# A change to a kernel

A Trainium2 kernel in Tile. Each change is traced through the code before it is run; then its result is given, and at the end why.

## The inputs

From the reference program:

~~~python
D_MODEL = 1024
BATCH = 1
SEQ = 256
DEPTH = 1
MIX_WIDTH = D_MODEL
M_HEADS = 4
M_HEAD_DIM = (MIX_WIDTH // 2) // M_HEADS
M_WIDTH = M_HEADS * M_HEAD_DIM
CONV_WIDTH = 4
CHUNK = 64
D_HEADS = 4
D_HEAD_DIM = (MIX_WIDTH // 2) // (2 * D_HEADS)
D_WIDTH = D_HEADS * 2 * D_HEAD_DIM
Q_BLOCK = 128
P_HEADS = 8
N_KEYS = 128
N_EXPERTS = N_KEYS * N_KEYS
P_TOPK = 16
P_QUERY_DIM = 256
P_HALF = P_QUERY_DIM // 2
TOKEN_BLOCK = 128
EPS = 1e-6
NEG = -1e30
N_HEADS = 8
HEAD_DIM = 64
ATTN_WIDTH = N_HEADS * HEAD_DIM
IDX_HEADS = 8
IDX_DIM = 64
TOPK_MAX = 256
CONV_CH = 512
CONV_WIDTH_2 = 31
D_FF = -(-8 * D_MODEL // (3 * 256)) * 256
N_MOD = 6
_drawn_inputs = setup_inputs
def setup_inputs(seed=0):
    out = dict(first_inputs(seed))
    for name, value in second_inputs(seed + 1).items():
        if name != "x":
            out[name + "_2"] = value
    return out
def setup_inputs(seed=0):
    import zlib
    import numpy as np
    out = dict(_drawn_inputs(seed))
    spreads = {}
    factors = {'norm1_g': 8.0,
     'conv_b': 8.0,
     'mlstm_norm_g': 8.0,
     'lambda_k1': 4.907,
     'lambda_q2': 5.778,
     'lambda_k2': 7.214,
     'diff_norm_g': 8.0,
     'norm2_g': 8.0,
     'peer_sub_keys': 2.794,
     'peer_u': 3.217,
     'peer_v': 2.68,
     'norm_mix_g_2': 4.287,
     'b_dw_2': 8.0,
     'conv_ln_g_2': 24.161,
     'conv_ln_b_2': 25.595,
     'norm_ffn_g_2': 8.0,
     'norm_final_g_2': 7.75}
    for name, (base, spread) in spreads.items():
        noise = np.random.default_rng([zlib.crc32(name.encode()), seed]).standard_normal(out[name].shape)
        drawn = base * np.exp(spread * noise) if base else spread * noise
        out[name] = __import__('jax').numpy.asarray(drawn.astype(out[name].dtype))
    for name, factor in factors.items():
        out[name] = (out[name] * factor).astype(out[name].dtype)
    return out
~~~

## The kernel

This version passes the check below. Parts that the changes do not touch are left out, as marked.

~~~python
import math
from collections import deque
from contextlib import ExitStack
import numpy as np
import concourse.bass as bass
import concourse.bacc as bacc
import concourse.tile as tile
from concourse import mybir
from concourse._compat import with_exitstack
from concourse.bass_utils import run_bass_kernel_spmd as _run
F32 = mybir.dt.float32
F32R = mybir.dt.float32r
BF = mybir.dt.bfloat16
F16 = mybir.dt.float16
U32 = mybir.dt.uint32
I32 = mybir.dt.int32
AF = mybir.ActivationFunctionType
OP = mybir.AluOpType
AX = mybir.AxisListType
PSUM = bass.MemoryType.PSUM
DRAM = bass.MemoryType.DRAM
T = 256
D = 1024
C = D // 128
EPS = 1e-6
LAM_INIT = 0.8 - 0.6 * math.exp(0.0)
MASKED = -1e30
TAKEN = -3e38
NB = 128
NPRE = 68
UTOP = 2
UKEEP = 7
TG = 16
OG = 8
RC = 16
RW = 8
GI = 8
LOADS = 9
SPLITS = 4
GSCALE = 32768.0
FA = 4
CT = "422666666664664654564455666677675764"
DE = (4, 6)
SC = (("s", "s", "a3"), ("s", "s", "a3", "a0", "a1"))
CH = "00001001221103110111101002120011"
FW = 2
PA = 7
HP = "0000001000000000100000000000000001000000"
SMALL = {}
# ... lines 50 to 56 left out
NSMALL = _o
class Kx:
    def __init__(self, ctx, tc, a, order):
        self.tc, self.nc, self.a, self.order = tc, tc.nc, a, order
        p = lambda **kw: ctx.enter_context(tc.tile_pool(**kw))
# ... lines 62 to 73 left out
        self.hi_dve = {k for k, f in zip(order, HP) if f == "1"}
        self.tasks, self.chores = [], deque()
        self.side_cycle, self.side_i = ("s",), 0
    def load(self, n, u):
        if (n, u) in self.seen:
            return
        d = self.a[n]
        u0 = u - u % 2
        k = min(2, d.shape[0] - u0)
        t = self.wraw.tile([128, 2, 1024], F32, name="raw")
        self.nc.sync.dma_start(t[:, :k], d[u0:u0 + k].rearrange("u p f -> p u f"))
        for i in range(k):
            self.raw[n, u0 + i] = t[:, i]
            self.seen.add((n, u0 + i))
    def fill(self, hi=None, lo=None):
        o = self.order
        while self.nload < min(len(o), self.pos + LOADS) and (hi is None or self.pos):
            self.load(*o[self.nload])
            self.nload += 1
        while self.nhi < min(len(o), self.pos + SPLITS + 1 if hi is None else hi):
            k = o[self.nhi]
            t = self.whip.tile([128, 1024], F32R, name="whi")
            if k in self.hi_dve:
                self.nc.vector.tensor_copy(t, self.raw[k])
            else:
                self.nc.scalar.copy(t, self.raw[k])
            self.ready[k] = t
            self.nhi += 1
        while self.nlo < min(len(o), self.pos + SPLITS if lo is None else lo):
            k = o[self.nlo]
            t = self.wlop.tile([128, 1024], F32R, name="wlo")
# ... lines 105 to 109 left out
    def w(self, n, u, fill=True):
        assert self.order[self.pos] == (n, u), (self.order[self.pos], n, u)
        if fill:
            self.fill()
        self.pos += 1
        return self.ready.pop((n, u))
    def tick(self, chores=1):
        for g in list(self.tasks):
            if next(g, self) is self:
                self.tasks.remove(g)
        for _ in range(chores):
            if self.chores:
                self.chores.popleft()()
    def drain(self):
        while self.tasks:
            self.tick(0)
    def main(self):
        return self.mainp.tile([128, 512], F32, name="m")
    def side(self):
        t = self.side_cycle[self.side_i % len(self.side_cycle)]
        self.side_i += 1
        if t == "s":
            return self.sidep.tile([128, 512], F32, name="s")
        return self.accp.tile([128, 512], F32, name=t)
    def bank(self, i):
        return self.accp.tile([128, 512], F32, name=f"a{i}")
    def sm(self, name):
        a, b = SMALL[name]
        return self.small[:, a:b]
    def mm3(self, out, w, x, start, stop):
        mm = self.nc.tensor.matmul
        kw = dict(skip_group_check=True)
        mm(out, w[0], x[0], start=start, stop=False, **kw)
        mm(out, w[0], x[1], start=False, stop=False, **kw)
        mm(out, w[1], x[0], start=False, stop=stop, **kw)
    def chunk(self, w, x, out, nk=8, off=0):
        for k in range(nk):
            s = slice(off + k * 128, off + (k + 1) * 128)
            self.mm3(out, (w[0][:, s], w[1][:, s]), (x[0][:, k], x[1][:, k]), k == 0, k == nk - 1)
    def unit(self, n, u, x):
        w = self.w(n, u)
        p = self.main()[:, :T]
        self.chunk(w, x, p)
        return p
    def units(self, n, u, x, get, fill=True):
        ws = [self.w(n, u, fill), self.w(n, u + 1, False)]
        ps = [get(i)[:, :T] for i in range(2)]
        for k in range(8):
            for w, p in zip(ws, ps):
                s = slice(k * 128, (k + 1) * 128)
                self.mm3(p, (w[0][:, s], w[1][:, s]), (x[0][:, k], x[1][:, k]), k == 0, k == 7)
        return ps
# ... lines 162 to 171 left out
        def step(n):
            if ahead:
                s = slice(n * 128, (n + 1) * 128)
                for w, p in zip(ws, outs):
                    self.mm3(p[:, :T + 2], (w[0][:, s], w[1][:, s]), (hi[:, n], lo[:, n]), n == 0, n == 7)
# ... lines 177 to 206 left out
    def settle_raw(self, i, rstd, t, scale=1.0):
        nc, p = self.nc, self.outs[i]
        b = self.normp.tile([128, 1], F32, name="stb", bufs=6)
        nc.vector.tensor_scalar(b, p[:, T:T + 1], scale, None, op0=OP.mult)
        nc.vector.tensor_tensor(t, p[:, :T], rstd, op=OP.mult)
        return t, b
    def settle(self, i, rstd, out, func=AF.Identity, scale=1.0):
        t, b = self.settle_raw(i, rstd, out, scale)
        self.nc.scalar.activation(t, t, func, bias=b, scale=scale)
    def kunit(self, n, u, x, banks, first, last):
        w = self.w(n, u)
        for i in range(8):
            s = slice(i * 128, (i + 1) * 128)
            self.mm3(banks[i // 2][:, (i % 2) * T:(i % 2 + 1) * T], (w[0][:, s], w[1][:, s]), x,
                     first and i % 2 == 0, last)
    def kpair(self, units, xs, banks, first, last):
        ws = [self.w(n, u, i == 0) for i, (n, u) in enumerate(units)]
        for b in range(4):
            for w, x, f, l in zip(ws, xs, (first, False), (False, last)):
                for i in (2 * b, 2 * b + 1):
                    s = slice(i * 128, (i + 1) * 128)
                    self.mm3(banks[b][:, (i % 2) * T:(i % 2 + 1) * T], (w[0][:, s], w[1][:, s]), x,
                             f and i % 2 == 0, l)
    def split(self, hi, lo, src):
        self.nc.scalar.copy(hi, src)
        self.nc.vector.tensor_tensor(lo, src, hi.bitcast(F32), op=OP.subtract)
    def rsqrt_start(self, v, shape, pool, eps=EPS):
        nc = self.nc
        y = pool.tile(shape, F32, name="rs_y")
        t = pool.tile(shape, F32, name="rs_t", bufs=1)
        nc.scalar.activation(t, v, AF.Ln, bias=self.eps[:shape[0]] if eps else 0.0)
        nc.scalar.activation(y, t, AF.Exp, scale=-0.5)
        return v, y, t, eps
    def rsqrt_end(self, r):
        nc = self.nc
        v, y, t, eps = r
        nc.vector.scalar_tensor_tensor(t, v, eps, y, op0=OP.add, op1=OP.mult)
        nc.vector.scalar_tensor_tensor(t, t, -0.5, y, op0=OP.mult, op1=OP.mult)
        nc.vector.scalar_tensor_tensor(y, t, 1.5, y, op0=OP.add, op1=OP.mult)
        return y
    def rsqrt(self, v, shape, pool, eps=EPS):
        return self.rsqrt_end(self.rsqrt_start(v, shape, pool, eps))
    def row_rstd(self, v, table, eps=EPS):
        r = self.rsqrt_start(v, [128, T], self.normp, eps)
        self.nc.scalar.preload_act_table_set(table)
        return self.rsqrt_end(r)
    def mean_sq(self, ps, x, c, n, pool, mat=None, scale=1.0):
        sq = pool.tile([128, T], F32, name="sq", tag="sq")
        self.nc.scalar.activation(sq, x, AF.Square, scale=scale)
        self.nc.tensor.matmul(ps, self.mean_d if mat is None else mat, sq, start=c == 0, stop=c == n - 1)
    def modulated(self, rstd, gain, shift):
        nc = self.nc
        hi, lo = self.pair()
        ts = []
        self.fill(self.pos + 3, self.nlo)
        for c in range(9):
            if c < 8:
                t = self.normp.tile([128, T], F32, name="mdt", bufs=2)
# ... lines 265 to 274 left out
    def pair(self):
        return [self.normp.tile([128, 8, T], F32R, name=n) for n in ("hi", "lo")]
    def lnexp(self):
        self.nc.scalar.preload_act_table_set("natural_log_exp_and_others")
    def top16(self, groups):
        v = self.nc.vector
        for s, w, val, idx in groups:
            v.max(val[:, 0:8], s)
        for s, w, val, idx in groups:
            v.max_index(idx[:, 0:8], val[:, 0:8], s)
        for s, w, val, idx in groups:
            v.match_replace(w, val[:, 0:8], s, TAKEN)
        for s, w, val, idx in groups:
            v.max(val[:, 8:16], w)
        for s, w, val, idx in groups:
            v.max_index(idx[:, 8:16], val[:, 8:16], w)
    def mod_chunk(self, i, u, w, pool):
        junk = pool.tile([128, 1024], BF, name="junk", bufs=1)
        self.nc.vector.scalar_tensor_tensor(junk, w, 0.5, self.silu_c[i], op0=OP.mult, op1=OP.mult,
                                            accum_out=self.mod[i][:, u:u + 1])
    def mod_chores(self, seq, pool, ahead, queue, first=None):
        raw = {}
        def load(j, queue=queue):
            if j < len(seq):
                i, u = seq[j]
                raw[j] = pool.tile([128, 1024], F32, name="mraw", tag="mraw", bufs=ahead)
                queue.dma_start(raw[j], self.c_rows(i) if u is None else self.a[("ada_w", "w_ada")[i]][u])
        def one(j):
            i, u = seq[j]
            if u is None:
                self.silu_c[i] = pool.tile([128, D], F32, name="silu", bufs=1)
                self.silu_vec(i, raw.pop(j))
            else:
                self.mod_chunk(i, u, raw.pop(j), pool)
            load(j + ahead)
# ... lines 310 to 312 left out
    def mod_bias(self, i, c0, c1):
        m = self.mod[i]
        b = self.sm("ada_b" if i == 0 else "b_ada")
        self.nc.vector.tensor_tensor(m[:, c0:c1], m[:, c0:c1], b[:, c0:c1], op=OP.add)
    def make_gain(self, j, scale, g):
        o = self.gain[:, 8 * j:8 * j + 8]
        self.nc.vector.scalar_tensor_tensor(o, scale, 1.0, g, op0=OP.add, op1=OP.mult)
        return o
    def c_rows(self, i):
        c = self.a[("c", "c_2")[i]]
        return bass.AP(tensor=c.tensor, offset=c.offset, ap=[[0, 128], [1, D]])
    def silu_vec(self, i, c):
        nc, t = self.nc, self.silu_c[i]
        nc.scalar.activation(t, c, AF.Tanh, scale=0.5)
        nc.vector.scalar_tensor_tensor(t, t, 1.0, c, op0=OP.add, op1=OP.mult)
    def setup(self):
        nc, a, const = self.nc, self.a, self.const
        self.eps = const.tile([128, 1], F32, name="eps")
        nc.vector.memset(self.eps, EPS)
        self.one = const.tile([128, 1], F32, name="one")
        nc.vector.memset(self.one, 1.0)
        self.mean_d = const.tile([128, 128], F32, name="mean_d")
        nc.vector.memset(self.mean_d, 1.0 / D)
        self.gain = const.tile([128, 32], F32, name="gain")
        self.mean_c = const.tile([128, 128], F32, name="mean_c")
        nc.vector.memset(self.mean_c, 1.0 / 512)
        io = const.tile([128, 128], F32, name="io")
        nc.gpsimd.iota(io, pattern=[[1, 128]], base=0, channel_multiplier=-1, allow_small_or_imprecise_dtypes=True)
        self.ident = const.tile([128, 128], F32, name="ident")
        nc.vector.tensor_scalar(self.ident, io, 0.0, None, op0=OP.is_equal)
        self.cmask = const.tile([128, 128], F32, name="cmask")
        nc.vector.tensor_scalar(self.cmask, io, 0.0, MASKED, op0=OP.is_gt, op1=OP.mult)
    def setup_rows(self, pool):
        nc = self.nc
        self.rowone = pool.tile([128, 4, 4], F32, name="rowone")
        nc.vector.memset(self.rowone, 0.0)
        self.rowmean = pool.tile([128, 4, 4], F32, name="rowmean")
# ... lines 350 to 353 left out
        self.sel = pool.tile([4, 4, 128], F32, name="sel")
# ... lines 355 to 357 left out
        self.zrow = pool.tile([4, T], F32, name="zrow")
        nc.vector.memset(self.zrow, 0.0)
        self.orow = pool.tile([4, T], F32, name="orow")
        nc.vector.memset(self.orow, 1.0)
    def token_major(self, n, x, dst, chores, each=None):
        ps = [self.bank(0), self.bank(1)]
        for u in range(4):
            w = self.w(n, u)
            for i in range(2):
                k = 2 * u + i
                for tt in range(2):
                    s = slice(tt * 128, (tt + 1) * 128)
                    m = slice(i * 512, (i + 1) * 512)
                    self.mm3(ps[tt], (x[0][:, k, s], x[1][:, k, s]), (w[0][:, m], w[1][:, m]), k == 0, k == 7)
                if each:
                    each(k)
            if u < 3:
                self.tick(next(chores))
        for tt in range(2):
            self.nc.scalar.copy(dst[:, tt], ps[tt])
        self.tick(next(chores))
    def block1_mix(self):
        nc, tc, a = self.nc, self.tc, self.a
        self.mod = [self.const.tile([128, 48], F32, name=f"mod{i}") for i in range(2)]
        mt = self.mod[0]
        with ExitStack() as ctx:
            big = ctx.enter_context(tc.tile_pool(name="b1", bufs=1))
            tmp = ctx.enter_context(tc.tile_pool(name="b1t", bufs=2))
# ... lines 386 to 388 left out
            craw = tmp.tile([128, D], F32, name="mraw", bufs=2)
            nc.sync.dma_start(craw, self.c_rows(0))
            self.silu_c[0] = tmp.tile([128, D], F32, name="silu", bufs=1)
# ... lines 392 to 394 left out
            held = [big.tile([128, 8, T + 2], F32, name=f"hold{j}") for j in range(4)]
            hold = [t.rearrange("p k t -> p (k t)")[:, :2048].rearrange("p (u f) -> p u f", u=2) for t in held]
            wg = big.tile([128, 8, 36], F32, name="wgate")
            lq = big.tile([128, 4, 64], F32, name="lq")
            def sc_load(j):
                t = self.wraw.tile([128, 2, 1024], F32, name="raw")
                nc.sync.dma_start(t, pair(8 + 2 * j))
                return t
# ... lines 403 to 431 left out
            xs = big.tile([128, 8, T], F32, name="xs", tag="yhi")
            wgh = big.tile([128, 8, 36], F32R, name="wgate_h")
            wgl = big.tile([128, 8, 36], F32R, name="wgate_l")
            self.split(wgh, wgl, wg)
            def scaled(j):
                for c in range(2 * j, min(2 * j + 2, 8)):
                    nc.vector.scalar_tensor_tensor(xs[:, c], self.x[:, c], gn[:, c:c + 1], rstd,
                                                   op0=OP.mult, op1=OP.mult)
# ... lines 440 to 458 left out
            R = lambda n: big.tile([4, T], F32, name=n)
# ... lines 460 to 462 left out
            acol = big.tile([128, 2, 4], F32, name="acol")
            gr = self.side()
            def gate(k):
                self.mm3(gr[:36, :T], (wgh[:, k], wgl[:, k]), (hi[:, k], lo[:, k]), k == 0, k == 7)
            def gates():
# ... lines 468 to 485 left out
                nc.vector.tensor_copy(acol, p[:, :8].rearrange("p (s h) -> p s h", s=2))
            self.token_major("w_mv", h, vm, iter([0] * 4), gate)
            self.chores.extend(self.mod_chores([(0, u) for u in range(16, 40)], tmp, 2, nc.sync))
            self.tasks.append(gates())
            self.tick(0)
            qk = [heads(hold[1][:, i]) for i in range(2)]
            cw, cb = self.sm("conv_w"), self.sm("conv_b")
            nT, so = (heads(hold[2][:, i]) for i in range(2))
            yhi = big.tile([128, 8, T], F32R, name="yhi", tag="yhi")
            ylo = big.tile([128, 8, T], F32R, name="ylo")
            rden = self.bank(2)
            def conv(p, ch, dst):
                ac = tmp.tile([128, T], F32, name="cacc", bufs=2)
                nc.scalar.activation(ac, p, AF.Identity, scale=cw[:, ch * 4 + 3:ch * 4 + 4], bias=cb[:, ch:ch + 1])
                for d in range(1, 4):
                    nc.vector.scalar_tensor_tensor(ac[:, d:], p[:, :T - d], cw[:, ch * 4 + 3 - d:ch * 4 + 4 - d],
                                                   ac[:, d:], op0=OP.mult, op1=OP.add)
                yield
                th = tmp.tile([128, T], F32, name="cth")
                nc.scalar.activation(th, ac, AF.Tanh, scale=0.5)
                yield
                nc.vector.scalar_tensor_tensor(dst, th, 1.0, ac, op0=OP.add, op1=OP.mult)
            def mlstm(hd):
# ... lines 509 to 514 left out
                Dw = tmp.tile([128, 2, T], F32, name="Dw", bufs=2)
# ... lines 516 to 545 left out
                sq = tmp.tile([128, T], F32, name="sq1", tag="sq")
                nc.scalar.copy(nT[:, hd], pn[:, :T])
                nc.scalar.activation(sq, nT[:, hd], AF.Square)
                yield
                nc.tensor.matmul(rden[:4, T:], self.rowmean[:, hd], sq, start=False, stop=hd == 3,
# ... lines 551 to 564 left out
                hg = big.tile([128, 4], F32, name="hg")
                nc.vector.tensor_scalar(hg, self.sm("mlstm_norm_g"), 0.5, None, op0=OP.mult)
                yield
                for i in range(4):
# ... lines 569 to 571 left out
                    nc.tensor.matmul(pb, self.sel[:, i], rd, start=True, stop=True)
                    nc.vector.scalar_tensor_tensor(nT[:, i], nT[:, i], hg[:, i:i + 1], pb, op0=OP.mult, op1=OP.mult)
            ch = iter([int(n) for n in CH])
            self.side_cycle = SC[0]
            for u in range(8):
                p = self.unit("w_mqk", u, h)
                self.tasks.append(conv(p, (u % 2) * 4 + u // 2, qk[u % 2][:, u // 2]))
                if u % 2 == 1:
                    self.tasks.append(mlstm(u // 2))
                self.tick(next(ch))
            lam = big.tile([128, 2], F32, name="lam")
            lj = tmp.tile([128, T], F32, name="lj", tag="sq")[:, :64]
# ... lines 584 to 587 left out
            nlam = big.tile([128, 1], F32, name="nlam")
            nc.vector.tensor_tensor(nlam, lam[:, 1:2], lam[:, 0:1], op=OP.subtract)
            nc.vector.tensor_scalar(nlam, nlam, LAM_INIT, None, op0=OP.subtract)
            dg = big.tile([128, 1], F32, name="dg")
            nc.vector.tensor_scalar(dg, self.sm("diff_norm_g"), 1.0 - LAM_INIT, None, op0=OP.mult)
            self.token_major("w_dv", h, vd, ch)
            qd, oT = (heads(hold[3][:, i]) for i in range(2))
            kd = [big.tile([128, 2, T], F32, name=f"kd{i}") for i in range(2)]
# ... lines 596 to 598 left out
            def diff(hd, tt):
                ns = 128 * (tt + 1)
                t0 = tt * 128
                yield
                if tt:
                    yield
                p = self.side().rearrange("p (a s) -> p a s", a=2)
                for i in range(2):
                    nc.tensor.matmul(p[:, i, :ns], qd[:, hd, t0:t0 + 128], kd[hd % 2][:, i, :ns],
                                     start=i == 0, stop=True, skip_group_check=True)
                S = tmp.tile([128, 2, T], F32, name="S", bufs=3)
                mx = tmp.tile([128, 2], F32, name="mx", bufs=4)
                Z = tmp.tile([128, 2], F32, name="Z", bufs=4)
                nc.vector.tensor_tensor(S[:, :, t0:ns], p[:, :, t0:ns],
                                        self.cmask[:, None].to_broadcast([128, 2, 128]), op=OP.add)
                if tt:
                    nc.scalar.copy(S[:, :, :t0], p[:, :, :t0])
                nc.vector.tensor_reduce(mx, S[:, :, :ns], axis=AX.X, op=OP.max, negate=True)
                yield
                for i in range(2):
                    nc.scalar.activation(S[:, i, :ns], S[:, i, :ns], AF.Exp, bias=mx[:, i:i + 1],
                                         accum_out=Z[:, i:i + 1])
                yield
                nc.vector.reciprocal(Z, Z)
                nc.vector.tensor_tensor(Z[:, 1:2], Z[:, 1:2], nlam, op=OP.mult)
                nc.scalar.mul(S[:, 1, :ns], S[:, 1, :ns], Z[:, 1:2])
                nc.vector.scalar_tensor_tensor(S[:, 0, :ns], S[:, 0, :ns], Z[:, 0:1], S[:, 1, :ns],
                                               op0=OP.mult, op1=OP.add)
                yield
                pt = self.side()
                for s in range(tt + 1):
                    nc.tensor.transpose(pt[:, s * 128:(s + 1) * 128], S[:, 0, s * 128:(s + 1) * 128], self.ident)
                aT = tmp.tile([128, 2, 128], F32, name="aT", bufs=2)
                nc.scalar.copy(aT[:, :tt + 1], pt[:, :ns].rearrange("p (s t) -> p s t", t=128))
                yield
                po = self.side()
                for s in range(tt + 1):
                    nc.tensor.matmul(po[:, :128], vd[:, s, hd * 128:(hd + 1) * 128], aT[:, s],
                                     start=s == 0, stop=s == tt)
                nc.scalar.copy(oT[:, hd, t0:t0 + 128], po[:, :128])
            osq = heads(hold[0][:, 0])
            def diff_end(hs, wait):
                for _ in range(wait):
                    yield
                sq = [osq[:, i] for i in hs]
                for i, q in zip(hs, sq):
                    nc.scalar.activation(q, oT[:, i], AF.Square)
                yield
                pr = self.side()
                for i, q in zip(hs, sq):
                    nc.tensor.matmul(pr[:4, :T], self.rowmean[:, i], q, start=i == hs[0], stop=i == hs[-1])
                yield
                f = self.rsqrt(pr[:4, :T], [4, T], tmp)
                yield
                for i in hs:
                    pb = self.side()[:, :T]
                    nc.tensor.matmul(pb, self.sel[:, i], f, start=True, stop=True)
                    od = tmp.tile([128, T], F32, name="od")
                    nc.vector.scalar_tensor_tensor(od, oT[:, i], dg, pb, op0=OP.mult, op1=OP.mult)
                    self.split(yhi[:, 4 + i], ylo[:, 4 + i], od)
            for u in range(8):
                p = self.unit("w_dqk", u, h)
                hd = u // 2
                if u % 2 == 0:
                    nc.scalar.mul(qd[:, hd], p, 0.125)
                else:
                    for i in range(2):
                        r = slice(64 * i, 64 * i + 64)
                        nc.scalar.copy(kd[hd % 2][r, i], p[r])
                    self.tasks += [diff(hd, 0), diff(hd, 1)]
                self.tick(next(ch))
            self.tasks += [diff_end((0, 1, 2), DE[0]), diff_end((3,), DE[1])]
            for u in range(4):
                p = self.unit("w_mo", u, h)
                nc.scalar.activation(so[:, u], p, AF.Tanh, scale=0.5)
                self.tick(next(ch))
                nc.vector.scalar_tensor_tensor(nT[:, u], so[:, u], 1.0, nT[:, u], op0=OP.add, op1=OP.mult)
                self.split(yhi[:, u], ylo[:, u], nT[:, u])
            self.lnexp()
            self.side_cycle = ("s",)
            banks = [self.bank(i) for i in range(4)]
            for k in range(4):
                self.kunit("w_out", k, (yhi[:, k], ylo[:, k]), banks, k == 0, False)
                self.tick(next(ch))
            for k in range(4, 6):
                self.kunit("w_out", k, (yhi[:, k], ylo[:, k]), banks, False, False)
                self.tick(next(ch))
            self.drain()
            while self.chores:
# ... lines 688 to 690 left out
            gn = self.make_gain(1, mt[:, 32:40], self.sm("norm2_g"))
            self.kpair([("w_out", k) for k in (6, 7)], [(yhi[:, k], ylo[:, k]) for k in (6, 7)], banks, False, True)
            xg = [big.tile([128, 8, T + 2], F32R, name=f"xg{j}", tag=f"hold{2 + j}") for j in range(2)]
            sq = heads(hold[1].rearrange("p u f -> p (u f)"))
# ... lines 695 to 697 left out
    def peer(self):
# ... lines 699 to 701 left out
        big = ctx.enter_context(tc.tile_pool(name="pb", bufs=1))
        actp = ctx.enter_context(tc.tile_pool(name="pact", bufs=NPRE + 1))
        drp = ctx.enter_context(tc.tile_pool(name="pdr", bufs=1, space=DRAM))
        c1 = ExitStack()
        pz = c1.enter_context(tc.tile_pool(name="pz", bufs=1))
        ig = pz.tile([128, 2, T, 2], F16, name="ig")
# ... lines 708 to 710 left out
        pk = c2.enter_context(tc.tile_pool(name="pk", bufs=1))
        c2a = ExitStack()
        pkk = c2a.enter_context(tc.tile_pool(name="pkk", bufs=1))
        keys = pkk.tile([128, 16, 128], F32, name="keys")
# ... lines 715 to 717 left out
        qp0 = pk.tile([128, 2, T], F32, name="qp0")
# ... lines 719 to 721 left out
        for i in range(2):
            acts[i] = actp.tile([128, T], F32, name="act")
            self.settle(2 + i, rstd, acts[i], AF.Gelu)
        gd = drp.tile([128, T // TG, 128, TG], F32, name="gd")
        def U(b):
            p = self.unit("peer_u", b, h)
            acts[b] = t = actp.tile([128, T], F32, name="act")
            nc.scalar.activation(t, p, AF.Gelu)
        pre = deque(range(2, NPRE))
        with c2:
            pkt = c2a.enter_context(tc.tile_pool(name="pkt", bufs=2))
            sx = [pk.tile([128, 8, 2, 16], U32, name=f"sx{i}") for i in range(2)]
            fx = [pk.tile([128, 8, 16], U32, name=f"fx{i}") for i in range(2)]
            fv = [pk.tile([128, 8, 16], F32, name=f"fv{i}") for i in range(2)]
            pick = pk.tile([128, 16, 8, 16], BF, name="pick")
            identb = pk.tile([128, 128], BF, name="identb")
            nc.scalar.copy(identb, self.ident)
            def topk(hd, qp):
                ps = [self.side(), self.side()]
# ... lines 741 to 745 left out
                sv_ = [pkt.tile([128, 2, 16], F32, name=f"sv{i}") for i in range(2)]
                grp = []
                for tt in range(2):
                    for i in range(2):
                        w = pkt.tile([128, 128], F32, name=f"tkw{tt}{i}", bufs=1)
                        grp.append((ps[tt][:, i * 128:(i + 1) * 128], w, sv_[tt][:, i], sx[tt][:, hd, i]))
                self.top16(grp)
                yield
                grp = []
                for tt in range(2):
                    cf = pkt.tile([128, 80], F32, name=f"cand{tt}", bufs=1)
# ... lines 757 to 762 left out
                    w = pkt.tile([128, 80], F32, name=f"cw{tt}", bufs=1)
                    grp.append((cf, w, fv[tt][:, hd], fx[tt][:, hd]))
                self.top16(grp)
            self.tasks.append(topk(0, qp0))
            for hd in range(1, 8):
                qp = pkt.tile([128, 2, T], F32, name="qp", bufs=2)
                if hd == 1:
                    for i, p in enumerate(self.units("w_query", 2, h, lambda i: self.bank(2 + i), False)):
                        nc.scalar.copy(qp[:, i], p)
                        self.tick()
                for i in range(2 if hd > 1 else 0):
                    p = self.unit("w_query", 2 * hd + i, h)
                    nc.scalar.copy(qp[:, i], p)
                    self.tick()
                self.tasks.append(topk(hd, qp))
                if hd == 3:
# ... lines 779 to 788 left out
            pf_ = c2.enter_context(tc.tile_pool(name="pf", bufs=1))
            pft = c2.enter_context(tc.tile_pool(name="pft", bufs=2))
            posT = pf_.tile([128, 2, T], F32, name="posT")
            sxT = pf_.tile([128, 2, T], BF, name="sxT")
            def finish():
                g = [pf_.tile([128, 8, 16], F32, name=f"g{tt}") for tt in range(2)]
                pf = [pf_.tile([128, 2, 8, 16], F32, name=f"pf{tt}") for tt in range(2)]
                sxf = [pf_.tile([128, 2, 8, 16], F32, name=f"sxf{tt}") for tt in range(2)]
# ... lines 797 to 800 left out
                for tt in range(2):
                    pi = pft.tile([128, 2, 8, 16], U32, name="pi")
# ... lines 803 to 805 left out
                    rm = pft.tile([128, 2, 8, 16], F32, name="rm")
# ... lines 807 to 809 left out
                    gm = pft.tile([128, 8, 16], F32, name="gm")
# ... lines 811 to 816 left out
                for tt in range(2):
                    gz = pft.tile([128, 8], F32, name="gz")
# ... lines 819 to 836 left out
                slot = pf_.tile([128, T], F32, name="slot")
# ... lines 838 to 841 left out
                for a0 in range(0, 16, FA):
                    cur = []
                    for a in range(a0, a0 + FA):
# ... lines 845 to 847 left out
                        t = pft.tile([128, 2 * T], BF, name="hit", bufs=2 * FA)
# ... lines 849 to 866 left out
        with ExitStack() as c3:
            pg = c3.enter_context(tc.tile_pool(name="pg", bufs=1))
            pgt = c3.enter_context(tc.tile_pool(name="pgt", bufs=2))
            iob = pg.tile([128, 128], F16, name="iob")
# ... lines 871 to 874 left out
            def spread(c):
                if c < T // RC:
                    sh = [128, 2, RC * 2, RW]
                    rep[c] = t = pgt.tile(sh, F16, name="rep")
                    s = ig[:, :, c * RC:(c + 1) * RC].rearrange("p k t j -> p k (t j)")
                    nc.scalar.copy(t, s[:, :, :, None].to_broadcast(sh))
            def onehots(og):
# ... lines 882 to 886 left out
                o = pgt.tile([128, OG, 2, 128], F16, name="o")
                go = pgt.tile([128, OG, 2, 128], F16, name="go")
# ... lines 889 to 897 left out
            for og in range(T // OG):
# ... lines 899 to 901 left out
                if og % (TG // OG) == 0:
                    stg = pgt.tile([128, 128, TG], F32, name="stg")
# ... lines 904 to 917 left out
        with ExitStack() as c4:
            pv = c4.enter_context(tc.tile_pool(name="pv", bufs=2))
            seq = [(0, None)] + [(0, u) for u in range(40, 48)] + [(1, None)] + [(1, u) for u in range(48)]
            gts = {}
            def gload(i):
                if i * GI < NB:
                    gts[i] = gt = pv.tile([128, 8 * (T + 2)], F32, name="gt")[:, :8 * T].rearrange(
                        "p (g e) -> p g e", g=T // TG)
                    (nc.gpsimd if i < 2 else nc.scalar).dma_start(gt, gd[:, :, i * GI:(i + 1) * GI].rearrange("p g i t -> p g (i t)"))
            wts = {}
            def w_mult(b):
                if b >= NB:
                    return
                t = acts[b]
                gv = gts[b // GI][:, :, (b % GI) * TG:(b % GI + 1) * TG]
                tv = t.rearrange("p (g t) -> p g t", t=TG)
                nc.vector.tensor_tensor(tv, tv, gv, op=OP.mult)
                if b % GI == GI - 1:
                    gload(b // GI + 2)
            def w_hi(b):
                if b < NB:
                    wts[b] = pv.tile([128, T], F32R, name="wh", bufs=4)
                    nc.scalar.copy(wts[b], acts[b])
            def w_lo(b):
                if b < NB:
                    wl = pv.tile([128, T], F32R, name="wl", bufs=3)
                    nc.vector.tensor_tensor(wl, acts.pop(b), wts[b].bitcast(F32), op=OP.subtract)
                    wts[b] = (wts[b], wl)
# ... lines 946 to 970 left out
            f2 = pv.tile([128, 8], F32, name="f2", bufs=1)
            nc.vector.scalar_tensor_tensor(f2, fg, 1.0 / D, fg, op0=OP.mult, op1=OP.mult)
            fmean = pv.tile([128, 8, 128], F32, name="fmean", tag="mraw", bufs=2)
# ... lines 974 to 982 left out
            xg = [pv.tile([128, 8, T + 2], F32R, name=f"xg{j}", tag="gt") for j in range(2)]
            self.ps_x = self.residual(banks, mt[:, 40:48],
                                      [actp.tile([128, T], F32, name="act") for _ in range(9)], fmean,
                                      ([("w_u", i) for i in range(4)], gn, m1[:, 0:8], xg))
            self.v1 = self.normp.tile([128, T], F32, name="v1")
            nc.scalar.copy(self.v1, self.ps_x[:, :T])
            ms = actp.tile([128, T], F32, name="act")
# ... lines 990 to 993 left out
    def block2(self):
# ... lines 995 to 997 left out
        with ExitStack() as ctx:
            big = ctx.enter_context(tc.tile_pool(name="b2", bufs=1))
            tmp = ctx.enter_context(tc.tile_pool(name="b2t", bufs=2))
# ... lines 1001 to 1004 left out
            dw = big.tile([128, 124], F32, name="dw")
            nc.scalar.mul(dw, self.sm("w_dw"), 0.5)
            bd = self.sm("b_dw")
            hlb = big.tile([128, 4], F32, name="hlb")
            nc.scalar.mul(hlb, self.sm("conv_ln_b"), 0.5)
            hgm = big.tile([128, 8], F32, name="hgm")
            nc.scalar.mul(hgm, mt[:, 16:24], 0.5)
            qi = big.tile([128, 4, T], F32, name="qi", tag="qi")
            ki = big.tile([128, 2, T], F32, name="ki")
            nc.gpsimd.memset(ki[64:, 0], 0.0)
            nc.gpsimd.memset(ki[:64, 1], 0.0)
            wic = big.tile([128, 2, 8], F32, name="wic")
            score = big.tile([128, 2, T], F32, name="score")
            dist = big.tile([128, 2, T], F32, name="dist")
            nc.gpsimd.iota(dist, pattern=[[128, 2], [-1, T]], base=0, channel_multiplier=1,
                           allow_small_or_imprecise_dtypes=True)
            wiT = big.tile([8, T], F32, name="wiT")
            def weights():
                yield
                p = self.side()
                for tt in range(2):
                    nc.tensor.transpose(p[:, tt * 8:tt * 8 + 8], wiT[:, tt * 128:(tt + 1) * 128], self.ident[:8, :8])
                nc.vector.tensor_copy(wic, p[:, :16].rearrange("p (a b) -> p a b", a=2))
            def index(c, tt):
# ... lines 1029 to 1035 left out
                rl = tmp.tile([128, 2, T], F32, name="rl")
# ... lines 1037 to 1045 left out
            def select():
# ... lines 1047 to 1053 left out
                for r in range(8):
                    m8 = [tmp.tile([128, 8], F32, name=f"m8{tt}") for tt in range(2)]
# ... lines 1056 to 1071 left out
            PAD = 30
            z = big.tile([128, 4, PAD + T], F32, name="z")
            nc.gpsimd.memset(z[:, :, :PAD], 0.0)
            zc = big.tile([128, 4, T], F32, name="zc")
            zb = []
            def tap(c, k):
                w = dw[:, c * 31 + k:c * 31 + k + 1]
                zp = zb[c % 2][:, (c // 2) * T:(c // 2 + 1) * T]
                if k == 0:
                    nc.vector.tensor_scalar(zp, z[:, c, 0:T], w, bd[:, c:c + 1], op0=OP.mult, op1=OP.add)
                else:
                    nc.vector.scalar_tensor_tensor(zp, z[:, c, k:k + T], w, zp, op0=OP.mult, op1=OP.add)
            done = []
            lg, lb = self.sm("conv_ln_g"), self.sm("conv_ln_b")
            def ln():
# ... lines 1087 to 1094 left out
                sq = big.tile([128, 4, T], F32, name="lsq", tag="qi")
# ... lines 1096 to 1108 left out
                th = big.tile([128, 4, PAD + T], F32, name="lth", tag="z")[:, :, :T]
# ... lines 1110 to 1115 left out
                ch = big.tile([128, 4, PAD + T], F32R, name="ch", tag="z")[:, :, :T]
                nc.scalar.copy(ch, zc)
                yield
                cl = big.tile([128, 4, T], F32R, name="cl", tag="qi")
# ... lines 1120 to 1127 left out
            for c in range(4):
                sg = tmp.tile([128, T], F32, name="sg")
# ... lines 1130 to 1166 left out
            q2 = big.tile([128, 4, T], F32, name="q2", tag="q2")
            k2 = [big.tile([128, 2, T], F32, name=f"k2_{i}") for i in range(4)]
# ... lines 1169 to 1171 left out
            v2 = big.tile([128, 2, 512], F32, name="v2")
            gates = big.tile([128, 16, T], F32, name="gates")
            aT2 = big.tile([128, 4, T], F32, name="aT2")
            ah = big.tile([128, 4, T], F32R, name="ah")
            al = big.tile([128, 4, T], F32R, name="al")
            def attn(hp, tt):
# ... lines 1178 to 1180 left out
                S = tmp.tile([128, 2, T], F32, name="S2", bufs=4)
                mx = tmp.tile([128, 2], F32, name="mx2", bufs=4)
                Z = tmp.tile([128, 2], F32, name="Z2", bufs=4)
# ... lines 1184 to 1196 left out
                aT = tmp.tile([128, 2, 2, 128], F32, name="aTt", bufs=3)
# ... lines 1198 to 1265 left out
            xg = [big.tile([128, 8, T + 2], F32R, name=f"xg{j}") for j in range(2)]
# ... lines 1267 to 1272 left out
        with ExitStack() as ctx:
            big = ctx.enter_context(tc.tile_pool(name="f2", bufs=1))
            tmp = ctx.enter_context(tc.tile_pool(name="f2t", bufs=5))
            rstd = self.row_rstd(self.ps_x[:, :T], "exp_and_others")
            h = self.modulated(rstd, gn, mt[:, 24:32])
            hgf = big.tile([128, 8], F32, name="hgf")
            nc.scalar.mul(hgf, mt[:, 40:48], 0.5)
            nf = a["w_ffn_out"].shape[0]
            fg = big.tile([128, 2, 512], F32, name="fg")
            act = {}
            def ffn_out(j):
                self.kunit("w_ffn_out", j, act.pop(j), banks, j == 0, j == nf - 1)
            raw = [[tmp.tile([128, T], F32, name=f"st{k}", bufs=2) for k in range(3)] for _ in range(2)]
            bias = []
            for j in range(2):
                t, b = self.settle_raw(2 * j, rstd, raw[j][0])
                bias.append((b, self.settle_raw(2 * j + 1, rstd, raw[j][1])[1]))
                self.fill(self.pos + 4 + j, self.pos + 4 + j)
                half = self.normp.tile([128, 1], F32, name="stb", bufs=6)
                nc.vector.tensor_scalar(half, b, 0.5, None, op0=OP.mult)
                nc.scalar.activation(raw[j][2], t, AF.Tanh, bias=half, scale=0.5)
                nc.scalar.activation(t, t, AF.Identity, bias=b)
            self.fill(self.pos + 6, self.pos + 6)
            for j in range(nf):
                sa = tmp.tile([128, T], F32, name="sa")
                if j < 2:
                    p, q, th = raw[j]
                else:
                    if j == 2:
                        p, q = self.units("w_ffn_in", 4, h, lambda i: self.side(), False)
                    else:
                        p = self.unit("w_ffn_in", 2 * j, h)
                    th = sa
                    nc.scalar.activation(th, p, AF.Tanh, scale=0.5)
                nc.vector.scalar_tensor_tensor(sa, th, 1.0, p, op0=OP.add, op1=OP.mult)
                if j > 2:
                    q = self.unit("w_ffn_in", 2 * j + 1, h)
                if j < 2:
                    nc.vector.scalar_tensor_tensor(sa, q, bias[j][1], sa, op0=OP.add, op1=OP.mult)
                else:
                    nc.vector.tensor_tensor(sa, q, sa, op=OP.mult)
                act[j] = tuple(tmp.tile([128, T], F32R, name=n) for n in ("fh", "fl"))
                self.split(*act[j], sa)
                if j == 3:
                    banks = [self.bank(i) for i in range(4)]
                if j == 2:
                    self.fill()
# ... lines 1320 to 1329 left out
            z = big.tile([128, 2, 2, 512], F32, name="z")
            ss = [big.tile([128, 2], F32, name=f"ss{i}") for i in range(2)]
# ... lines 1332 to 1338 left out
            for i in range(2):
                for tt in range(2):
                    junk = tmp.tile([128, 512], F32, name="junk", bufs=2)
                    nc.scalar.activation(junk, tok[tt][i], AF.Square, scale=1.0 / 32, accum_out=ss[i][:, tt:tt + 1])
            for tt, i in ((0, 0), (1, 0), (0, 1)):
                nc.vector.tensor_tensor(z[:, tt, i], tok[tt][i], fg[:, i], op=OP.mult)
            ms = tmp.tile([128, 2], F32, name="ms")
# ... lines 1346 to 1356 left out
def unit_order():
    o = []
    add = lambda n, us: o.extend((n, u) for u in us)
    add("w_mv", range(4))
    add("w_mqk", range(8))
    add("w_dv", range(4))
    add("w_dqk", range(8))
    add("w_mo", range(4))
# ... lines 1365 to 1389 left out
def body(ctx, tc, a, out):
    ctx.enter_context(tc.manual_schedule())
    kx = Kx(ctx, tc, a, unit_order())
    kx.out = out
    kx.x = kx.const.tile([128, 8, T], F32, name="x")
    kx.small = kx.const.tile([128, NSMALL], F32, name="small")
    kx.block1_mix()
    kx.peer()
    kx.block2()
def _cols(w):
    k, n = w.shape
    return w.reshape(k // 128, 128, n // 128, 128).transpose(2, 1, 0, 3).reshape(n // 128, 128, k)
def _vec(v):
    return v.reshape(-1, 128).T
def prepare(**i):
    i = {k: np.asarray(v) for k, v in i.items()}
    w = i["w_in"][0]
    o = {}
    mq, mk, mv, mo, mi, mf, dq, dk, dv = np.split(
        w, [512, 1024, 1536, 2048, 2052, 2056, 2568, 3080], axis=1)
    def inter(a, b):
        a, b = _cols(a), _cols(b)
        return np.stack([a, b], axis=1).reshape(-1, 128, a.shape[2])
    def tokmaj(a):
        return a.reshape(4, 2, 128, 512).transpose(0, 2, 1, 3).reshape(4, 128, 1024)
    def half(a):
        return a.reshape(4, 128, 4, 2, 128).transpose(2, 1, 3, 0, 4).reshape(4, 128, 1024)
# ... lines 1417 to 1422 left out
    o["w_gate"] = g.reshape(8, 128, 36).transpose(1, 0, 2)
    o["w_dqk"], o["w_dv"] = inter(dq, dk), tokmaj(dv)
    o["w_mqk"], o["w_mv"], o["w_mo"] = inter(mq, mk), tokmaj(mv), _cols(mo)
    o["w_out"] = i["w_out"][0].reshape(8, 128, 1024)
    o["lam"] = np.concatenate([i["lambda_q1"], i["lambda_k1"], i["lambda_q2"], i["lambda_k2"]], axis=0)
# ... lines 1428 to 1431 left out
    w = i["w_in_2"][0]
    q, k, v, qi, ki, wi, ua, ug, ga, gb = np.split(
        w, [512, 1024, 1536, 2048, 2112, 2120, 2632, 3144, 4168], axis=1)
    o["w_qi"] = _cols(np.concatenate([qi, ki, wi, np.zeros((D, 56), np.float32)], axis=1))
# ... lines 1436 to 1444 left out
    def put(name, v):
        a, b = SMALL[name]
        s[:v.shape[0], a:b] = v
# ... lines 1448 to 1467 left out
def build(arrays, dbg=()):
    nc = bacc.Bacc("TRN2", target_bir_lowering=False, num_devices=1)
    a = {n: nc.dram_tensor("in_" + n, v.shape, mybir.dt.from_np(v.dtype), kind="ExternalInput").ap()
         for n, v in arrays.items()}
    out = nc.dram_tensor("out_y", [T // 128, 128, D], F32, kind="ExternalOutput").ap()
    a["dbg"] = {n: nc.dram_tensor("out_" + n, s, F32, kind="ExternalOutput").ap() for n, s in dbg}
    with tile.TileContext(nc) as tc:
        body(tc, a, out)
    if not nc.is_finalized():
        nc.finalize()
    return nc
def kernel(**inputs):
    arrays = prepare(**inputs)
    nc = build(arrays)
    r = _run(nc, [{"in_" + n: v for n, v in arrays.items()}], core_ids=[0])
    y = r.results[0]["out_y"]
    return np.ascontiguousarray(y).reshape(1, T, D)
~~~

## The check

Each version is built for the chip and then run in the instruction-level simulator with its race detector on. The run must end, and the outputs must be finite and agree with the reference within bounds. A version can fail by a data race, a semaphore race, a deadlock, NaN or inf, wrong values, a read of memory that it has not written, or a refusal by the build. The simulator fills memory that was never written with NaN and refuses most reads of bytes that still belong to an earlier tile. Tile gives a tile its slot at its first write; tiles of one tag take their slots in the order in which the code first writes them, while other ready work may be reordered; a deadlock over slots is found when the kernel is built.

## Change 1, to the kernel above

~~~diff
--- before.py
+++ after.py
@@ -42,7 +42,7 @@
 CT = "422666666664664654564455666677675764"
 DE = (4, 6)
 SC = (("s", "s", "a3"), ("s", "s", "a3", "a0", "a1"))
-CH = "00001001221103110111101002120011"
+CH = "000101010102010020111211122210"
 FW = 2
 PA = 7
 HP = "0000001000000000100000000000000001000000"
@@ -573,12 +573,36 @@
                     nc.vector.scalar_tensor_tensor(nT[:, i], nT[:, i], hg[:, i:i + 1], pb, op0=OP.mult, op1=OP.mult)
             ch = iter([int(n) for n in CH])
             self.side_cycle = SC[0]
+            vb = [self.bank(0), self.bank(1)]
+            def values(u):
+                w = self.w("w_dv", u)
+                for i in range(2):
+                    for tt in range(2):
+                        s, m = slice(tt * 128, (tt + 1) * 128), slice(i * 512, (i + 1) * 512)
+                        k = 2 * u + i
+                        self.mm3(vb[tt], (hi[:, k, s], lo[:, k, s]), (w[0][:, m], w[1][:, m]), k == 0, k == 7)
+                if u == 3:
+                    for tt in range(2):
+                        nc.scalar.copy(vd[:, tt], vb[tt])
+            def so_unit(u):
+                p = self.unit("w_mo", u, h)
+                nc.scalar.activation(so[:, u], p, AF.Tanh, scale=0.5)
+            def y_head(u):
+                nc.vector.scalar_tensor_tensor(nT[:, u], so[:, u], 1.0, nT[:, u], op0=OP.add, op1=OP.mult)
+                self.split(yhi[:, u], ylo[:, u], nT[:, u])
             for u in range(8):
                 p = self.unit("w_mqk", u, h)
                 self.tasks.append(conv(p, (u % 2) * 4 + u // 2, qk[u % 2][:, u // 2]))
                 if u % 2 == 1:
-                    self.tasks.append(mlstm(u // 2))
+                    last = mlstm(u // 2)
+                    self.tasks.append(last)
                 self.tick(next(ch))
+                if 0 < u < 5:
+                    values(u - 1)
+                elif 4 < u < 7:
+                    so_unit(u - 5)
+                if 0 < u < 7:
+                    self.tick(next(ch))
             lam = big.tile([128, 2], F32, name="lam")
             lj = tmp.tile([128, T], F32, name="lj", tag="sq")[:, :64]
             for i in range(2):
@@ -590,7 +614,6 @@
             nc.vector.tensor_scalar(nlam, nlam, LAM_INIT, None, op0=OP.subtract)
             dg = big.tile([128, 1], F32, name="dg")
             nc.vector.tensor_scalar(dg, self.sm("diff_norm_g"), 1.0 - LAM_INIT, None, op0=OP.mult)
-            self.token_major("w_dv", h, vd, ch)
             qd, oT = (heads(hold[3][:, i]) for i in range(2))
             kd = [big.tile([128, 2, T], F32, name=f"kd{i}") for i in range(2)]
             for i in range(2):
@@ -667,13 +690,14 @@
                         nc.scalar.copy(kd[hd % 2][r, i], p[r])
                     self.tasks += [diff(hd, 0), diff(hd, 1)]
                 self.tick(next(ch))
+                if u < 6:
+                    next(last, None)
             self.tasks += [diff_end((0, 1, 2), DE[0]), diff_end((3,), DE[1])]
-            for u in range(4):
-                p = self.unit("w_mo", u, h)
-                nc.scalar.activation(so[:, u], p, AF.Tanh, scale=0.5)
+            for u in (2, 3):
+                so_unit(u)
                 self.tick(next(ch))
-                nc.vector.scalar_tensor_tensor(nT[:, u], so[:, u], 1.0, nT[:, u], op0=OP.add, op1=OP.mult)
-                self.split(yhi[:, u], ylo[:, u], nT[:, u])
+                y_head(u - 2)
+                y_head(u)
             self.lnexp()
             self.side_cycle = ("s",)
             banks = [self.bank(i) for i in range(4)]
@@ -1358,10 +1382,13 @@
     o = []
     add = lambda n, us: o.extend((n, u) for u in us)
     add("w_mv", range(4))
-    add("w_mqk", range(8))
-    add("w_dv", range(4))
+    light = [("w_dv", i) for i in range(4)] + [("w_mo", i) for i in range(2)]
+    for u in range(8):
+        add("w_mqk", (u,))
+        if 0 < u < 7:
+            o.append(light[u - 1])
     add("w_dqk", range(8))
-    add("w_mo", range(4))
+    add("w_mo", (2, 3))
     add("w_out", range(8))
     pre = deque(range(NPRE))
     for hd in range(8):
~~~

### Trace

1. The diff, hunk by hunk.
- `CH`: 32 digits become 30. They feed `ch`, the chore count of each `tick`.
- The `w_mqk` loop: new `vb` (PSUM tags a0, a1), `values`, `so_unit`, `y_head` and `last`. Trips 1 to 6 gain a light unit and a second `tick`.
- `self.token_major("w_dv", h, vd, ch)` is removed, and its four ticks with it.
- The `w_dqk` loop: `next(last, None)` after the tick for u < 6.
- The `w_mo` loop: four units and four ticks become two units and two ticks; `y_head` writes `nT`, `yhi` and `ylo` for two heads after each.
- `unit_order`: `w_dv` 0..3 and `w_mo` 0..1 are interleaved with `w_mqk`; `w_mo` 2, 3 stay after `w_dqk`.

2. Does `ch` run dry? The new printed draws are 8 + 6 in the `w_mqk` loop, 8 in `w_dqk`, 2 in `w_mo` and 4 + 2 in `w_out`, 30 in all. The new string has 30 digits. The old printed draws were 8 + 4 + 8 + 4 + 6 = 30 out of 32 digits, so two were spare as far as the printed lines go. The string suffices.

3. Does the weight order match the assertion in `w`? The code consumes mqk0; mqk1, dv0; mqk2, dv1; mqk3, dv2; mqk4, dv3; mqk5, mo0; mqk6, mo1; mqk7; then dqk 0..7, mo 2, 3, and out 0..7. `unit_order` adds mqk u and then `light[u - 1]` for u = 1..6, with `light` = dv0..dv3, mo0, mo1. The sequences are identical, so `assert self.order[self.pos] == (n, u)` holds.

4. Do the accumulations of `values` survive the interleaving? `vb[0]` and `vb[1]` are whole tiles, [128, 512] F32, 2 KiB, one bank each. k = 2u + i runs 0..7, with start at u = 0, i = 0 only and stop at u = 3, i = 1. Other groups open meanwhile lie in main, s, a3 or a2, because `self.side_cycle = SC[0]` is ("s", "s", "a3") and `rden` is a2. The Trainium skill's PSUM page confines a first matmul's clearing of bits to its own bank and quadrants, so these sums stand. The earlier a0 and a1 tiles were copied out in the first `token_major`. `nc.scalar.copy(vd[:, tt], vb[tt])` reads PSUM with ScalarE into SBUF, which is legal. Closed.

5. Is `so` written in time for `y_head`? `so_unit(0)` and `so_unit(1)` run at u = 5 and 6, and 2 and 3 run in the later loop. `y_head(0)` and `y_head(2)` follow `so_unit(2)`; `y_head(1)` and `y_head(3)` follow `so_unit(3)`. Every head's `so` is traced first.

6. Is `nT` finished for `y_head`? The body of `mlstm` is partly left out, so steps are counted. In the old code `mlstm(3)` had 1 + 4 + 8 + 1 = 14 steps before `nT[0]` was read, and 16 and 17 before `nT[2]` and `nT[3]`. Now it has 1 + 8 + 6 + 1 = 16 before heads 0 and 2, and 17 before heads 1 and 3. No head gets fewer steps than before. The removed ticks were made up here by `next(last, None)`. An exhausted generator advanced again in `tick` returns the default and is removed, so that is harmless.

7. Can the extra `next(last, None)` run ahead of its producer? At mqk7's tick, `conv` takes its first step and `mlstm(3)` its first. At dqk u = 0, `conv` takes its second step (tanh), and `mlstm(3)` takes its second and then, by the extra call, its third. `conv` writes `qk` only in its third step, at u = 1. Whether the third step of `mlstm` reads `qk` is in left-out lines; this stays open and is not guessed at.

8. The other tasks that lived off the removed ticks are the two `diff_end` generators, appended after the `w_dqk` loop with `DE = (4, 6)`, which the diff leaves alone. Does `diff_end((0, 1, 2), 4)` still write `yhi[:, 4]` before it is read? Its calls by hand:
- calls 1 to 4: the `for _ in range(wait): yield` loop;
- call 5: the squares, then `yield`;
- call 6: the `pr` matmuls, then `yield`;
- call 7: `f = self.rsqrt(...)`, then `yield`;
- call 8: `self.split(yhi[:, 4 + i], ylo[:, 4 + i], od)` for i = 0, 1, 2.

Old schedule: the four `w_mo` ticks are calls 1 to 4, and the ticks after `w_out` k = 0..3 are calls 5 to 8. Then `self.kunit("w_out", k, (yhi[:, k], ylo[:, k]), ...)` with k = 4 comes just after call 8. The fit was exact.

New schedule: `w_mo` 2 and 3 give calls 1 and 2. `w_out` k = 0, 1, 2, 3 give calls 3, 4, 5, 6. The k = 4 `kunit` is traced next, when only the `pr` matmuls have been issued. Its tick is call 7. The k = 5 `kunit` reads `yhi[:, 5]`, and only its tick is call 8, which writes chunks 4 to 6.

9. Could something else advance the task or write those bytes first? From the `w_dqk` loop to `self.drain()`, `tick` is called only by the printed loops and by `drain`. `kunit` calls `w`, `fill` and `mm3`, none of which ticks. `self.drain()` stands after k = 5. `next(last, None)` advances `mlstm(3)` only. `y_head(u)` writes `yhi[:, 0..3]` and `ylo[:, 0..3]` alone. No printed line writes chunk 4 of either tile before the k = 4 `kunit`.

Could dependency tracking repair it? The order tracked is the one in which instructions are traced: a read traced before the write becomes the earlier access, and the later `split` waits for it, not the reverse.

10. What does the k = 4 `kunit` find? `yhi` has `tag="yhi"`, the tag of `xs`, in pool b1 with bufs=1. Chunk 4 therefore lies on bytes that `xs` last wrote and `yhi` has never written. `ylo` has its own tag, and its chunk 4 is unwritten too. The first matmul of `mm3` takes `x[0]` = `yhi[:, 4]` as its moving operand, so the bad read happens at once, before any value could be compared.

11. What of chunk 7? `diff_end((3,), 6)` would need ten calls and gets eight before `self.drain()`; the drain finishes it before `kpair` reads chunks 6 and 7. That read is sound.

12. Weighing. The reads of `yhi[:, 4]` and `yhi[:, 5]` before their `split` follow from the trace order and are certain; the question in step 7 is only possible, and would show as finite wrong numbers at the end. The expected failure is a read, at `w_out` unit 4, of bytes that the tile never wrote and that still hold the earlier `xs` tile. A refused read of the unwritten `ylo[:, 4]` would be the alternative symptom.

Verdict before the run: it reads memory that it has not written, or goes out of bounds (chance of passing: 3 in 100).

### Result

The version read memory that it had not written, or went out of bounds.

~~~text
RuntimeError: Attempt to read data for sbuf tensor yhi_392 (id: 98) accessed memory that's potentially conflicting with
  - xs_209 (line 432, id: 57)
~~~

## Trying a fix

Step 8 found it, with step 10: the message's yhi_392 (id 98) still holds the bytes of xs_209 (line 432, id 57), both of tag "yhi". With `DE[0]` left at 4, a repair needs two more task steps before k = 4. Lowering DE[0] to 2 squares head 2 too early. Step 7's question is still open.

~~~diff
--- before.py
+++ after.py
@@ -691,5 +691,5 @@
                     self.tasks += [diff(hd, 0), diff(hd, 1)]
                 self.tick(next(ch))
-                if u < 6:
+                if 0 < u < 7:
                     next(last, None)
             self.tasks += [diff_end((0, 1, 2), DE[0]), diff_end((3,), DE[1])]
@@ -698,4 +698,5 @@
                 self.tick(next(ch))
                 y_head(u - 2)
+                self.tick(0)
                 y_head(u)
             self.lnexp()
~~~

Four calls precede w_out again, so call 8 splits chunks 4 to 6 before k = 4. diff(2, 1) ends at call 4, before the squares at call 5. tick(0) draws no digit from ch. Moving the six extra advances to u = 1..6 puts conv's third step before that of mlstm(3), and both versions have taken 14 steps by u = 6. The changed phase of PSUM side tiles in left-out mlstm lines is the main risk. Chance of passing: 80 in 100.

The patched version passed the check.

The pass confirms that eight `diff_end` steps before `w_out` unit 4 are enough; it was not run on a chip. `self.tick(0)` cures the fault: it moves the write ahead of the read and keeps the change. It gives up some spread, with two task steps to each late `w_mo` unit. The later start of the `next(last, None)` advances rests on a guess at left-out `mlstm` lines. This pass does not answer step 7's doubt.

## Why change 1 failed

The deciding rule comes from the check's text: the simulator refuses most reads of bytes that still belong to an earlier tile, this matmul operand's among them. Before the change, four `w_mo` ticks and the four after `w_out` 0..3 gave the task exactly the eight advances it needs, so nothing but that tick count protected the read. A chip would be harmed too: by the code, the matmul takes leftover data as mixer output, and the later split cannot mend it.

The trace in hindsight. The forecast was right. Step 8 decided it, and step 10 named the earlier tile through the shared tag. Two sentences of the trace are too broad, neither of them decisive. Step 8 calls the two `diff_end` generators the other tasks that lived off the removed ticks, but `diff(1, ...)`, `diff(2, ...)` and `diff(3, ...)` were still pending in the `w_mo` loop too, and the generators of `mlstm` had lived off the ticks removed with `token_major`. As for the `diff` tasks, they advance in the same ticks as `diff_end`, so their order to it is unchanged. That order is why a shorter wait alone would not do: `diff(2, 1)` ends at call 4.

Step 6 says that no head gets fewer steps, but it counts `mlstm(3)` alone. With the change, `mlstm(2)` gets 14 advances before `nT[2]` is read, against 18 before it; the patched version gives it 15, which its pass shows to be enough.

Recounted for the change: 30 digits against 30 draws; 16 and 17 advances of `mlstm(3)` before the `y_head` calls; eight of the needed ten for chunk 7 before `drain`. Steps 6 and 7 lean on the partly left-out `mlstm`, and step 9's claim that `fill` does not tick passes over a few unprinted lines. The pass bears out the `vb` sums of step 4 for the simulator. It does not settle step 7, since the patched version moves the extra advances.

To carry over. When a change removes ticks from a loop that advances generators, count each pending generator's steps to its write against the ticks left before the first traced read of those bytes.
